# A change to a kernel

A Trainium2 kernel in Tile. Each change is traced through the code before it is run; then its result is given, and at the end why.

## The inputs

From the reference program:

~~~python
D_MODEL = 1024
BATCH = 1
SEQ = 512
DEPTH = 2
MEM_LEN = 256
GRID_W = 64
CHUNK = 128
Q_BLOCK = 128
EPS = 1e-6
GM_GROUPS = 4
GM_GROUP_DIM = 128
GM_WIDTH = GM_GROUPS * GM_GROUP_DIM
HEAD_DIM = 64
N_Q_HEADS = 8
N_KV_HEADS = 2
Q_PER_KV = N_Q_HEADS // N_KV_HEADS
ATT_WIDTH = N_Q_HEADS * HEAD_DIM
KV_WIDTH = N_KV_HEADS * HEAD_DIM
ROPE_THETA = 10000.0
MIX_WIDTH = GM_WIDTH + ATT_WIDTH
IN_WIDTH = 2 * GM_WIDTH + ATT_WIDTH + 2 * KV_WIDTH
SPLITS = (GM_WIDTH, 2 * GM_WIDTH, 2 * GM_WIDTH + ATT_WIDTH, 2 * GM_WIDTH + ATT_WIDTH + KV_WIDTH)
X_HEADS = 4
X_HEAD_DIM = D_MODEL // X_HEADS
N_EXPERTS = 16
EC_FACTOR = 2
EXPERT_FF = 1024
PLE_DIM = 256
N_EVEN = (DEPTH + 1) // 2
N_ODD = DEPTH // 2
RWKV_HEADS = 8
RWKV_HEAD_DIM = 64
RWKV_WIDTH = RWKV_HEADS * RWKV_HEAD_DIM
DECAY_RANK = 64
ICLR_RANK = 64
GATE_RANK = 128
RWKV_SHIFT_COLS = 3 * RWKV_WIDTH + DECAY_RANK + ICLR_RANK
RWKV_COLS = RWKV_SHIFT_COLS + GATE_RANK
RWKV_GN_EPS = 64e-5
HYENA_COLS = 3 * HYENA_WIDTH
def setup_inputs(seed=0):
    out = dict(first_inputs(seed))
    for name, value in second_inputs(seed + 1).items():
        if name != "x":
            out[name + "_2"] = value
    return out
def setup_inputs(seed=0):
    import zlib
    import numpy as np
    out = dict(_drawn_inputs(seed))
    spreads = {}
    factors = {'xattn_norm_g': 4.101,
     'mem_norm_g': 3.825,
     'rwkv_w_up_2': 2.758,
     'rwkv_a0_2': 6.008,
     'rwkv_ln_w_2': 8.0,
     'rwkv_ln_b_2': 8.0,
     'hy_f_freq_2': 2.73,
     'na_norm_2': 8.0,
     'na_q_g_2': 8.0,
     'na_k_g_2': 8.0,
     'na_rpb_2': 8.0,
     'ffn_norm_2': 4.071,
     'ffn_conv_b_2': 4.104,
     'ple_norm_2': 150.154}
    for name, (base, spread) in spreads.items():
        noise = np.random.default_rng([zlib.crc32(name.encode()), seed]).standard_normal(out[name].shape)
        drawn = base * np.exp(spread * noise) if base else spread * noise
        out[name] = jnp.asarray(drawn.astype(out[name].dtype))
    for name, factor in factors.items():
        out[name] = (out[name] * factor).astype(out[name].dtype)
    return out
~~~

## The kernel

This version passes the check below. Parts that the changes do not touch are left out, as marked.

~~~python
import math
from contextlib import ExitStack, contextmanager, nullcontext
import numpy as np
import concourse.bass as bass
import concourse.tile as tile
from concourse import mybir
from concourse.masks import make_identity
F32 = mybir.dt.float32
F32R = mybir.dt.float32r
I32 = mybir.dt.int32
AF = mybir.ActivationFunctionType
OP = mybir.AluOpType
AX = mybir.AxisListType
PSUM = bass.MemoryType.PSUM
P = 128
L = 512
D = 1024
KT = D // P
TT = L // P
EPS = 1e-6
W = 256
# ... lines 22 to 41 left out
def prepare(f):
# ... lines 43 to 72 left out
    mk = []
    for j in (0, 1, 3):
        c = 16 * j + cq
        cs = np.clip(c - 8, 0, 48)
        col = 16 * j - 8 + fr_
# ... lines 78 to 137 left out
class Kern:
    def __init__(self, tc, ctx, d):
# ... lines 140 to 143 left out
        self.dram = ctx.enter_context(tc.tile_pool(name="dram", bufs=1, space=bass.MemoryType.DRAM))
# ... lines 145 to 149 left out
        self.ident = self.const.tile([P, P], F32, name="ident")
# ... lines 151 to 155 left out
    def pool(self, name, bufs=1, side=None, **kw):
        return self.tc.tile_pool(name=name, bufs=bufs, side=side, reuse_waits="tile", **kw)
    @contextmanager
    def base(self, name, xsrc, slots=8):
# ... lines 160 to 196 left out
    def bank(self, tag):
        return self.ps.tile([P, 512], F32, name=tag, tag=tag, bufs=self.banks[tag])
# ... lines 199 to 206 left out
    def split(self, hi, lo, src, scale=None):
# ... lines 208 to 214 left out
    def weight(self, src, kt=KT, w=W):
        nc = self.nc
        n = -(-kt * w // 1024)
        hi = self.wsp.tile([P, kt, w], F32R, name="whi", tag="whi")
        lo = self.wsp.tile([P, kt, w], F32R, name="wlo", tag="wlo")
        for i in range(n):
            sl = slice(i * kt // n, (i + 1) * kt // n)
            raw = self.wraw.tile([P, kt // n, w], F32, name="wraw", tag="wraw")
# ... lines 223 to 229 left out
        nc.tensor.matmul(out, st[0], mv[0], start=first, stop=False)
        nc.tensor.matmul(out, st[0], mv[1], start=False, stop=False)
        self.last = nc.tensor.matmul(out, st[1], mv[0], start=False, stop=last).ins
    def x_split(self, g, src=None, kt=KT):
        src = self.xT if src is None else src
        hi = self.xs.tile([P, kt, L], F32R, name="xhi", tag="xhi", bufs=1)
        lo = self.xs.tile([P, kt, L], F32R, name="xlo", tag="xlo", bufs=1)
# ... lines 237 to 248 left out
        ps = self.sm()
# ... lines 250 to 264 left out
        self.perm, self.router, self.waiting, self.n_seen = perm, router, [], 0
# ... lines 266 to 283 left out
        nc, ps = self.nc, self.acc
# ... lines 285 to 295 left out
        self.waiting = []
# ... lines 297 to 329 left out
        ps = (bank or self.sm)()
# ... lines 331 to 340 left out
        ps = self.mm()[:, 0:n]
# ... lines 342 to 345 left out
    def linear_m(self, wsrc, tiles, x, evict, kt=KT):
# ... lines 347 to 358 left out
        ps = self.mm()
# ... lines 360 to 375 left out
    def mix(self, l):
        nc, tc, d = self.nc, self.tc, self.d
        with self.pool(f"mix{l}", 1) as pool, self.pool(f"mixt{l}", 2) as tp:
# ... lines 379 to 391 left out
            for i, s in ((0, 0.125), (1, 1.0)):
                A = pool.tile([P, TT, 32, 2], F32, name=f"ropeA{i}")
                B = pool.tile([P, TT, 32, 2], F32, name=f"ropeB{i}")
# ... lines 395 to 420 left out
            for h0, h1 in ((8, 10), (0, 8)):
# ... lines 422 to 429 left out
                A, B = tabs[0 if h0 == 0 else 1]
                for t in range(TT):
                    q = qk[:, t, h0:h1, :]
                    t1 = tp.tile([P, n, 64], F32, name="rt1", tag="ut", bufs=4)
# ... lines 434 to 459 left out
            def ev_u(m, ps):
                t1 = tp.tile([P, L], F32, name="ut", tag="ut", bufs=4)
# ... lines 462 to 472 left out
            for g in range(4):
# ... lines 474 to 477 left out
                t1 = tp.tile([P, TT, P], F32, name="gmt", tag="ut", bufs=4)
# ... lines 479 to 507 left out
            for b, src in ((0, uT), (1, atT)):
                _, bc = self.stats(src, 4, 512)
# ... lines 510 to 526 left out
        ps = self.tp()
# ... lines 528 to 534 left out
    def mem_kv(self, l, lean=False):
        nc, d = self.nc, self.d
        with self.pool(f"memw{l}", 2, side="right") as wsp, self.pool(f"memr{l}", 2 if lean else 4, side="right") as ring, \
                self.pool(f"mem{l}", side="right") as pool, self.pool(f"memt{l}", 2, side="right") as tp:
            env = dict(wsp=wsp, wraw=ring, **(self.aside() if lean else {}))
            with self.using(**env):
# ... lines 541 to 546 left out
                nxt = self.weight(d["xa_kv"][l, 0])
            yield
            kd = self.dram.tile([P, KT, 256], F32, name=f"kd{l}")
            vd = self.dram.tile([P, 2, D], F32, name=f"vd{l}")
# ... lines 551 to 558 left out
            for c in range(8):
                w = nxt
                for s in range(2):
                    with self.using(**env):
                        if s == 0 and c < 7:
                            nxt = self.weight(d["xa_kv"][l, c + 1])
# ... lines 565 to 572 left out
    def xattn(self, l):
        nc, tc, d = self.nc, self.tc, self.d
        with self.pool(f"xa{l}", 1) as pool, self.pool(f"xat{l}", 2) as tp:
# ... lines 576 to 586 left out
            def ev_q(m, ps):
                t1 = self.tmp.tile([P, L], F32, name="qt", tag="sq")
# ... lines 589 to 627 left out
    def moe(self, l, fill):
        nc, tc, d = self.nc, self.tc, self.d
        E, S = 16, 64
# ... lines 631 to 686 left out
                slot = rp.tile(shp, F32, name="slot")
# ... lines 688 to 802 left out
    def ffn(self, i):
        nc, tc, d = self.nc, self.tc, self.d
        with self.pool(f"ffn{i}", 1) as pool, self.pool(f"ffnt{i}", 2) as tp:
            x = self.x_split(f"ffn_g{i}")
            self.norms()
            def conv(m, ps, acc):
                us = tp.tile([P, L], F32, name="us", tag="us")
# ... lines 810 to 841 left out
    def ple(self, i):
        nc, tc, d = self.nc, self.tc, self.d
        with self.pool(f"ple{i}", 1) as pool, self.pool(f"plet{i}", 2) as tp:
# ... lines 845 to 856 left out
            def ev(m, ps):
                t1 = tp.tile([P, L], F32, name="pg", tag="pg")
# ... lines 859 to 869 left out
                self.add_x(m, t1)
# ... lines 871 to 874 left out
    def na(self):
        nc, tc, d = self.nc, self.tc, self.d
        with self.pool("na", 1) as pool:
            hi = self.xs.tile([P, KT, L], F32R, name="xhi", tag="xhi", bufs=1)
            lo = self.xs.tile([P, KT, L], F32R, name="xlo", tag="xlo", bufs=1)
            for k in range(KT):
                g = self.vec("na_g", k)
                src = self.by_col(self.xT[:, k, :])
                h = hi[:, k, :].rearrange("p (c r) -> p c r", r=8)
                nc.scalar.activation(h, src, AF.Copy, scale=g)
                nc.vector.scalar_tensor_tensor(lo[:, k, :].rearrange("p (c r) -> p c r", r=8), src, g, h.bitcast(F32),
# ... lines 886 to 889 left out
            def ev(c, t, ps):
# ... lines 891 to 894 left out
                else:
                    sl = slice((c - 8) * W, (c - 7) * W)
                    up = slice(0, 64) if t == 0 else slice(64, P)
# ... lines 898 to 910 left out
            with self.weights("na0"):
                self.linear_tm(d["na_w"], range(8), (hi, lo), ev)
                for i in range(2):
                    ss = pool.tile([P, TT, 16], F32, name=f"nass{i}")
                    rinv = pool.tile([P, TT, 16], F32, name=f"nari{i}")
                    for t in range(TT):
                        for hh in range(2):
                            sq = self.tmp.tile([P, 8, 64], F32, name="nasq", tag="sq")
                            nc.scalar.activation(sq, qk[i][:, t, hh * 8:hh * 8 + 8, :], AF.Square)
                            nc.vector.tensor_reduce(ss[:, t, hh * 8:hh * 8 + 8], sq, axis=AX.X, op=OP.add)
# ... lines 921 to 924 left out
                    for t in range(TT):
                        eng = nc.vector if t % 2 else nc.gpsimd
                        eng.tensor_tensor(qk[i][:, t], qk[i][:, t], rinv[:, t].unsqueeze(2).to_broadcast([P, 16, 64]), op=OP.mult)
                self.linear_tm(d["na_w"], range(8, 12), (hi, lo), ev)
            with self.pool("naa", 1) as ap, self.pool("nat", 2) as tp:
                kz = [[ap.tile([P, 2, L], F32R, name=f"nakz{b}{i}") for i in range(2)] for b in range(2)]
                for b in range(2):
                    for i in range(2):
                        for e in range(2):
                            half = slice(64, P) if e == 0 else slice(0, 64)
                            nc.gpsimd.memset(kz[b][i][half, e, :].bitcast(F32), 0.0)
                oh = self.xs.tile([P, KT, L], F32R, name="xhi", tag="xhi", bufs=1)
                ol = self.xs.tile([P, KT, L], F32R, name="xlo", tag="xlo", bufs=1)
                def prep(pr):
                    hs = slice(2 * pr, 2 * pr + 2)
                    ps = self.fl()
                    for t in range(TT):
                        nc.tensor.transpose(ps[:, t * P:(t + 1) * P], qk[1][:, t, hs, :].rearrange("p a c -> p (a c)"), self.ident)
                    kh, kl = kz[pr % 2]
                    for e in range(2):
                        r = slice(e * 64, e * 64 + 64)
                        self.split(kh[r, e, :], kl[r, e, :], ps[r, :], self.vec("na_kg", 0)[r])
                    ps = self.fl()
                    for t in range(TT):
                        nc.tensor.transpose(ps[:, t * P:(t + 1) * P], qk[0][:, t, hs, :].rearrange("p a c -> p (a c)"), self.ident)
# ... lines 950 to 953 left out
                nxt = prep(0)
                for pr in range(8):
                    hs = slice(2 * pr, 2 * pr + 2)
                    qh, ql, kh, kl = nxt
                    if pr < 7:
                        nxt = prep(pr + 1)
                    po = self.sm()
                    sums = tp.tile([P, TT, 2], F32, name="nasm", tag="nasm")
                    for j in range(TT):
# ... lines 963 to 965 left out
                        nc.tensor.matmul(s, sel, mask[:, (0, 1, 1, 2)[j], f0 * 8:f0 * 8 + n].unsqueeze(1).to_broadcast([16, 2, n]),
# ... lines 967 to 970 left out
                        nc.vector.tensor_tensor(pe, s, bias[:, hs, f0 * 8:f0 * 8 + n], op=OP.add)
                        nm = tp.tile([P, 2], F32, name="nanm", tag="nanm", bufs=4)
                        nc.vector.tensor_reduce(nm, pe, axis=AX.X, op=OP.max, negate=True)
# ... lines 974 to 979 left out
                        for ci, (a, b, _) in enumerate(pieces):
                            for e in range(2):
                                nc.tensor.transpose(tps[0:b - a, ci, e, :], pe[:, e, a:b], self.ident)
                        cp = nc.vector.tensor_copy if j == 1 else nc.scalar.copy
                        if n == 256:
                            cp(PT, tps)
                        else:
                            for ci, (a, b, _) in enumerate(pieces):
                                cp(PT[0:b - a, ci], tps[0:b - a, ci])
                        for e in range(2):
                            h = 2 * pr + e
                            for ci, (a, b, vi) in enumerate(pieces):
                                nc.tensor.matmul(po[:, j * P + e * 64:j * P + e * 64 + 64], PT[0:b - a, ci, e, :],
                                                 vs[0:b - a, vi, h * 64:h * 64 + 64], start=(ci == 0), stop=(ci == 1))
                    nc.vector.reciprocal(sums, sums)
                    o = tp.tile([P, TT, 2, 64], F32, name="nao", tag="nape", bufs=3)
                    nc.vector.tensor_tensor(o, po.rearrange("p (t e c) -> p t e c", t=TT, e=2),
                                            sums.unsqueeze(3).to_broadcast([P, TT, 2, 64]), op=OP.mult)
                    ps = self.sm()
                    for t in range(TT):
                        nc.tensor.transpose(ps[:, t * P:(t + 1) * P], o[:, t].rearrange("p e c -> p (e c)"), self.ident)
# ... lines 1001 to 1008 left out
    def mix2_begin(self, late, xd):
        nc = self.nc
        self.xs = late.enter_context(self.pool("xs0", side="right"))
# ... lines 1012 to 1014 left out
        self.rbc = self.xs.tile([P, L], F32, name="rbc")
        nc.scalar.copy(self.rbc, bc)
# ... lines 1017 to 1019 left out
    def mix2(self, x, late):
        nc, tc, d = self.nc, self.tc, self.d
        H = 64
        yd = self.dram.tile([2, 4, P, L], F32, name="yd")
        hd = self.dram.tile([8, P, L], F32, name="hd")
        ad = self.dram.tile([4, P, L], F32, name="ad")
        with self.pool("m2c") as pool, self.pool("m2r", 2) as self.wraw, \
                self.psum("m2", mm=2, ea=2, iv=2, st=1, py=1):
            hp = 0
            rw = Rwkv(self, pool, ad)
            zd = rw.zd = self.dram.tile([12, P, L], F32, name="zd")
            with self.pool("m2w", 2, side="right") as self.wsp, self.pool("m2h", 2, side="right") as tp:
# ... lines 1032 to 1038 stand in the diff
                    nc.scalar.activation(acc, us, AF.Identity, bias=self.vec("hb", j), scale=w[1])
                    nc.vector.scalar_tensor_tensor(acc[:, 1:L], us[:, 0:L - 1], w[0], acc[:, 1:L], op0=OP.mult, op1=OP.add)
                    nc.vector.scalar_tensor_tensor(acc[:, 0:L - 1], us[:, 1:L], w[2], acc[:, 0:L - 1], op0=OP.mult, op1=OP.add)
                    if j < 4:
                        nc.sync.dma_start(hd[j], acc)
                    elif j < 8:
                        s1[j - 4] = acc
                    else:
# ... lines 1047 to 1053 stand in the diff
                rw.begin()
                for _ in rw.elementwise(0):
                    pass
                rw.values(0)
                rw.products(0)
                rw.inverse(0)
# ... lines 1060 to 1101 stand in the diff
                        nc.tensor.transpose(ps[:, t * P:(t + 1) * P], sT[:, t * P:(t + 1) * P], self.ident)
# ... lines 1103 to 1109 stand in the diff
                        fh, fl = self.weight(d["four"][ft, part], TT, P)
                        for k in range(TT):
# ... lines 1112 to 1118 stand in the diff
                        nc.vector.tensor_copy(re[0:1, 1, :], t1[0:1, 1, :])
                        nc.vector.memset(t1[0:1, :, :], 0.0)
                    nc.vector.tensor_tensor(re[:, 0, :], re[:, 0, :], t1[:, 1, :], op=OP.subtract)
                    nc.vector.tensor_tensor(re[:, 1, :], re[:, 1, :], t1[:, 0, :], op=OP.add)
                    for part in range(2):
                        nc.sync.dma_start(yd[part, ft, :, cs], re[:, part, :])
    def mix2_end(self, hd, yd, ad):
        nc, d = self.nc, self.d
        with self.pool("m2o") as pool, self.weights("m2o"), self.pool("m2ot", 2) as tp:
            hi = pool.tile([P, KT, L], F32R, name="chi")
            lo = pool.tile([P, KT, L], F32R, name="clo")
            with self.pool("m2y") as yp:
                Yf = [yp.tile([P, 8, L], F32R, name=f"Yf{i}") for i in range(2)]
                for part in range(2):
                    for k in range(0, 4, 2):
                        raw = self.wraw.tile([P, 2, L], F32, name="yraw", tag="wraw")
                        nc.sync.dma_start(raw, yd[part, k:k + 2].rearrange("k p c -> p k c"))
                        sl = slice(4 * part + k, 4 * part + k + 2)
                        self.split(Yf[0][:, sl, :], Yf[1][:, sl, :], raw)
                g = [self.weight(d["ifour"][h]) for h in range(2)]
                for ct in range(4):
                    xs = tp.tile([P, 2, L], F32, name="xs2", tag="xs2")
                    nc.sync.dma_start(xs[:, 0], hd[ct])
                    nc.sync.dma_start(xs[:, 1], hd[4 + ct])
                    nc.scalar.activation(xs[:, 1], xs[:, 1], AF.Copy, scale=self.vec("hbias", ct))
                    sl = slice(ct * P, (ct + 1) * P)
                    ps = self.mm()
                    for h in range(2):
                        for k in range(KT):
                            self.mm3(ps[:, h * W:(h + 1) * W], (Yf[0][:, k, sl], Yf[1][:, k, sl]),
                                     (g[h][0][:, k, :], g[h][1][:, k, :]), k == 0, k == KT - 1)
                    nc.vector.scalar_tensor_tensor(xs[:, 1], ps, self.rn[:, ct:ct + 1], xs[:, 1], op0=OP.mult, op1=OP.add)
                    nc.vector.tensor_tensor(xs[:, 1], xs[:, 1], xs[:, 0], op=OP.mult)
                    if self.dbg:
                        nc.vector.tensor_copy(self.xT[:, 4 + ct, :], xs[:, 1])
                    self.split(hi[:, 4 + ct, :], lo[:, 4 + ct, :], xs[:, 1])
            for k in range(4):
# ... lines 1156 to 1159 left out
                self.split(hi[:, k, :], lo[:, k, :], a)
# ... lines 1161 to 1163 left out
            self.linear_fm(d["mx_o"], range(4), (hi, lo), self.add_x)
    def hyena_kernel(self):
# ... lines 1166 to 1168 left out
        with self.pool("hkw", 2, side="right") as wsp, self.pool("hkr", 2, side="right") as ring, \
                self.pool("hk", side="right") as pool, self.pool("hkt", 2, side="right") as tp:
            env = dict(wsp=wsp, wraw=ring, **self.aside())
# ... lines 1172 to 1196 left out
            hp = [pool.tile([P, TT, 512], F32R, name=f"hp{i}") for i in range(2)]
            hm = [pool.tile([P, TT, 512], F32R, name=f"hm{i}") for i in range(2)]
            acc = pool.tile([P, 512], F32, name="hsum")
            for t in range(TT):
                dec = ring.tile([P, 512], F32, name="dec", tag="wraw")
# ... lines 1202 to 1214 left out
                for pair, op in ((hp, OP.add), (hm, OP.subtract)):
# ... lines 1216 to 1219 left out
            with self.using(**env):
                nxt = self.weight(d["four"][0, 0], TT, P)
# ... lines 1222 to 1227 left out
            for ft in range(4):
                for part, ker in enumerate((hp, hm)):
                    fh, fl = nxt
                    with self.using(**env):
                        if (ft, part) != (3, 1):
                            nxt = self.weight(d["four"][ft + part, 1 - part], TT, P)
# ... lines 1234 to 1237 left out
                    nc.scalar.copy(o, ps)
                    if part == 1 and ft == 0:
                        ps = self.fl()
                        for k in range(TT):
                            self.mm3(ps[0:1, :], (fh[:, k, 0:1], fl[:, k, 0:1]), (hp[0][:, k, :], hp[1][:, k, :]), k == 0, k == TT - 1)
                        nc.scalar.copy(o[0:1, :], ps[0:1, :])
                    nc.scalar.dma_start(self.cd[:, part, ft, :], o)
                    yield
class Rwkv:
    def __init__(self, K, pool, ad):
        self.K, self.pool, self.ad = K, pool, ad
        nc, d = K.nc, K.d
        H = 64
        t = lambda name, shape, dt=F32: pool.tile([P] + shape, dt, name=name)
        self.amask = t("amask", [2, 192])
        nc.scalar.dma_start(self.amask, d["amask"])
        self.lmask = t("lmask", [2, H], I32)
        nc.scalar.dma_start(self.lmask, d["lmask"])
        self.rst = t("rst", [L])
        nc.scalar.dma_start(self.rst, d["rst"].partition_broadcast(P))
        self.bones = t("bones", [P])
        nc.scalar.dma_start(self.bones, d["bones"])
        self.hsel = pool.tile([2, P], F32, name="hsel")
        nc.scalar.dma_start(self.hsel, d["hsel"])
        self.I2 = t("I2", [H])
        for e in range(2):
            hs = slice(e * H, e * H + H)
            nc.vector.tensor_copy(self.I2[hs, :], K.ident[hs, hs])
        self.omu = t("omu", [26])
# ... lines 1267 to 1287 stand in the diff
        return self.K.bank("ea")
    def iv(self):
        return self.K.bank("iv")
    def st(self):
        return self.K.bank("st")
    def ev(self, m, ps):
        K, nc = self.K, self.K.nc
        if m == 13:
            nc.vector.tensor_tensor(self.gd, ps, K.rbc, op=OP.mult)
# ... lines 1297 to 1299 left out
        nc.vector.tensor_tensor(z, ps, K.rbc, op=OP.mult)
        self.z[m] = z
    def shifted(self, out, z, dr, col):
        K, nc = self.K, self.K.nc
        m = K.vec("mu", 13 * dr + col)
        nc.scalar.activation(out, z, AF.Copy, scale=self.omu[:, 13 * dr + col:13 * dr + col + 1])
# ... lines 1306 to 1308 left out
            nc.vector.scalar_tensor_tensor(out[:, 0:L - 1], z[:, 1:L], m, out[:, 0:L - 1], op0=OP.mult, op1=OP.add)
    def begin(self):
        nc = self.K.nc
        for dr in range(2):
            self.shifted(self.wad[dr], self.z[12], dr, 12)
            nc.scalar.activation(self.wad[dr][0:64, :], self.wad[dr][0:64, :], AF.Tanh)
    def elementwise(self, pr):
        K, nc, d = self.K, self.K.nc, self.K.d
        c0 = math.exp(-0.5)
# ... lines 1318 to 1325 stand in the diff
                self.z[m] = self.pool.tile([P, L], F32, name="z", tag="z", bufs=3)
                nc.sync.dma_start(self.z[m], self.zd[m])
        zk, zr, zv = self.z[4 + pr], self.z[pr], self.z[8 + pr]
        bon = self.bons[pr] = t_("bon", bufs=2)
        for dr in range(2):
            psw = self.ea()
            nc.tensor.matmul(psw, lora[0:H, dr, :], self.wad[dr][0:H, :], start=True, stop=True)
            psa = self.ea()
            nc.tensor.matmul(psa, lora[H:P, dr, :], self.wad[dr][H:P, :], start=True, stop=True)
# ... lines 1335 to 1337 left out
            kd, rd, vd = t_("kd"), t_("rd"), t_("vd", bufs=2)
            self.shifted(kd, zk, dr, 4 + pr)
            self.shifted(rd, zr, dr, pr)
            self.shifted(vd, zv, dr, 8 + pr)
            sq = t_("t1")
            nc.scalar.activation(sq, kd, AF.Square, scale=K.vec("k_k", pr))
            ps = self.ea()
# ... lines 1345 to 1349 left out
            ps = self.ea()
            for t in range(TT):
                nc.tensor.transpose(ps[0:2, t * P:(t + 1) * P], kn[:, 2 * t:2 * t + 2], K.ident)
            knT = self.pool.tile([2, L], F32, name="knT", tag="ce", bufs=1)
            nc.scalar.copy(knT, ps[0:2, :])
            ps = self.ea()
            nc.tensor.matmul(ps, self.hsel, knT, start=True, stop=True)
            kk = t_("kk")
            nc.vector.scalar_tensor_tensor(kk, kd, K.vec("k_k", pr), ps, op0=OP.mult, op1=OP.mult)
            ks = t_("t1")
            nc.scalar.activation(ks, a, AF.Identity, bias=self.oka[:, pr:pr + 1], scale=K.vec("k_a", pr))
            nc.vector.tensor_tensor(kd, kd, ks, op=OP.mult)
            ci, ce = t_("ci"), t_("ce")
            nc.vector.tensor_tensor_scan(ci, self.rst, sg, initial=0.0, op0=OP.mult, op1=OP.add)
            tot = self.tile("tot", [8], 2)
            nc.vector.tensor_copy(tot, ch(ci)[:, :, H - 1])
            nc.scalar.activation(PC[:, dr, :], tot, AF.Exp, scale=-c0)
            if dr == 0:
                nc.vector.tensor_tensor(ce, ci, sg, op=OP.subtract)
            else:
                nc.vector.tensor_tensor(ch(ce), tot.unsqueeze(2).to_broadcast([P, 8, H]), ch(ci), op=OP.subtract)
                nc.vector.tensor_tensor(ci, ce, sg, op=OP.add)
            pi = t_("t1")
            nc.scalar.activation(pi, ci, AF.Exp, scale=-c0)
            nc.scalar.activation(ce, ce, AF.Exp, scale=-c0)
            nc.scalar.activation(ci, ci, AF.Exp, scale=c0)
            yield
# ... lines 1377 to 1385 stand in the diff
            if dr == 0:
                nc.vector.tensor_tensor(bon, ps, vd, op=OP.mult)
            else:
                nc.vector.tensor_tensor(rd, ps, vd, op=OP.mult)
# ... lines 1390 to 1441 stand in the diff
        flat = lambda x: x.rearrange("u e b s t -> (u e b) (s t)")
        Dn, Dr, R, W = (self.tile(n, [256]) for n in ("Dn", "Dr", "R", "W"))
        sq = lambda x: x.rearrange("p (s t) -> p s t", s=16)
        nc.sync.dma_start(Dn[0:H], flat(sc)[0:H])
        nc.sync.dma_start(Dr[H:P], flat(sc)[H:P])
        nc.gpsimd.tensor_copy(sq(Dn[H:P]), Dr[H:P].rearrange("p (s t) -> p t s", s=16))
        nc.gpsimd.memset(R, 0.0)
        nc.gpsimd.memset(R[:, 0:256:17], 1.0)
        nv, rv = sq(Dn), sq(R)
        for s in range(15):
            n, w = s + 1, 15 - s
            o = W[:, 0:n * w].rearrange("p (r t) -> p r t", r=n)
            nc.gpsimd.tensor_tensor(o, rv[:, 0:n, s].unsqueeze(2).to_broadcast([P, n, w]),
                                    nv[:, s, n:16].unsqueeze(1).to_broadcast([P, n, w]), op=OP.mult)
# ... lines 1456 to 1460 left out
        XQ = self.tile("XQ", [2, 8, H])
        X = XQ
        Q = self.tile("Q", [2, 8, H])
        nc.gpsimd.memset(M, 0.0)
        Mf = M.rearrange("p d c t -> p (d c) t")
        for e in range(2):
            for b in range(4):
                r0 = e * H + b * 16
                nc.sync.dma_start(Mf[r0:r0 + 16, :, b * 16:b * 16 + 16], sm[:, e, b].rearrange("u s t -> s u t"))
        f2 = lambda T: T.rearrange("p d c t -> p (d c t)")
        nc.vector.transpose(f2(X), f2(M))
        def prod(dr, lhs, rhs):
            ps = self.iv()
# ... lines 1474 to 1485 stand in the diff
        Q2 = self.tile("Q", [2, 8, B])
        for dr in range(2):
            i, o = (0, B) if dr == 0 else (B, 0)
            for c in range(8):
# ... lines 1490 to 1496 stand in the diff
            for e in range(2):
                rs = slice(e * H + o, e * H + o + B)
                nc.scalar.copy(Q2[rs, dr], ps[rs, dr * 256:dr * 256 + 256].rearrange("p (c t) -> p c t", t=B))
        ps = self.iv()
        for dr in range(2):
            i, o = (B, 0) if dr == 0 else (0, B)
            for c in range(8):
                for e in range(2):
                    r = e * H
                    nc.tensor.matmul(ps[r + o:r + o + B, (dr * 8 + c) * B:(dr * 8 + c + 1) * B],
                                     Q2[r + i:r + i + B, dr, c, :], M[r + i:r + i + B, dr, c, i:i + B],
                                     start=True, stop=True, tile_position=(r + i, r + o))
        for dr in range(2):
            i, o = (B, 0) if dr == 0 else (0, B)
# ... lines 1511 to 1581 stand in the diff
        Y = self.Y
        mean, var = self.tile("ymean", [8], 2), self.tile("yvar", [8], 2)
        nc.vector.tensor_reduce(mean, Y, axis=AX.X, op=OP.add)
        nc.vector.tensor_scalar(mean, mean, 1.0 / H, None, op0=OP.mult)
        nc.vector.tensor_tensor(Y, Y, mean.unsqueeze(2).to_broadcast([P, 8, H]), op=OP.subtract)
        sq = self.tile("ysq")
        nc.scalar.activation(sq, Y.rearrange("p c v -> p (c v)"), AF.Square)
        nc.vector.tensor_reduce(var, sq.rearrange("p (c v) -> p c v", v=H), axis=AX.X, op=OP.add)
        nc.vector.tensor_scalar(var, var, 1.0 / H, 64e-5, op0=OP.mult, op1=OP.add)
        nc.gpsimd.tensor_tensor(var, var, K.mhalf, op=OP.pow)
        nc.vector.tensor_tensor(Y, Y, var.unsqueeze(2).to_broadcast([P, 8, H]), op=OP.mult)
        ps = self.st()
        for c in range(8):
            for e in range(2):
                hs = slice(e * H, e * H + H)
                nc.tensor.matmul(ps[hs, c * H:(c + 1) * H], Y[hs, c, :], self.I2[hs, :], start=True, stop=True)
        o = self.tile("ysq")
        nc.scalar.activation(o, ps, AF.Identity, bias=K.vec("ln_b", pr), scale=K.vec("ln_w", pr))
        nc.vector.tensor_tensor(o, o, self.bons[pr], op=OP.add)
        gup = self.tile("gup", [P])
        nc.sync.dma_start(gup, K.d["g_up"][:, pr * P:(pr + 1) * P])
        ps = self.st()
        nc.tensor.matmul(ps, gup, self.gd, start=True, stop=True)
        nc.vector.tensor_tensor(o, o, ps, op=OP.mult)
        nc.sync.dma_start(self.ad[pr], o)
def body(tc, stop=None, start=None, **d):
    with ExitStack() as ctx:
        K = Kern(tc, ctx, d)
# ... lines 1610 to 1612 left out
        done = [start is None]
        K.dbg = stop == 'dbg'
        def run(name, fn):
# ... lines 1616 to 1620 left out
            return done[0] is None
# ... lines 1622 to 1624 left out
        def first():
            K.kv = {}
            for _ in K.mem_kv(0):
                pass
# ... lines 1629 to 1663 left out
def kernel(**inputs):
    import concourse.bacc as bacc
    from concourse.bass_utils import run_bass_kernel_spmd
    arrays = prepare({k: np.asarray(v) for k, v in inputs.items()})
# ... lines 1668 to 1675 left out
~~~

## The check

Each version is built for the chip and then run in the instruction-level simulator with its race detector on. The run must end, and the outputs must be finite and agree with the reference within bounds. A version can fail by a data race, a semaphore race, a deadlock, NaN or inf, wrong values, a read of memory that it has not written, or a refusal by the build. The simulator fills memory that was never written with NaN and refuses most reads of bytes that still belong to an earlier tile. Tile gives a tile its slot at its first write; tiles of one tag take their slots in the order in which the code first writes them, while other ready work may be reordered; a deadlock over slots is found when the kernel is built. The race detector takes semaphore waits and drains, with what follows from them, as order. Queue order serves between TensorE's matmuls and transposes, except in the row-tile case below; on another engine it does not order a compute instruction's write after an earlier compute instruction's read, whatever the distance. It also counts as data races, when nothing orders them, two engines on one PSUM bank and 32-partition quadrant, reads included; two matmuls from different row tiles of one tiling mode into one bank and quadrant; and two Pool instructions in which different Q7 cores both read or both write the same 16 partitions, the cores being counted from each operand's start partition. A wait on an engine's compute instruction covers its earlier compute instructions. Most reads of SBUF or PSUM bytes last written under another tensor's name are refused, padding included.

## Change 1, to the kernel above

~~~diff
--- before.py
+++ after.py
@@ -1032,7 +1032,7 @@
                 s1 = {}
                 def ev(m, ps):
                     j = m - 14
-                    us = tp.tile([P, L], F32, name="us", tag="us")
+                    us = tp.tile([P, L], F32, name="us", tag="us", bufs=1)
                     nc.vector.tensor_tensor(us, ps, self.rbc, op=OP.mult)
                     w = [self.vec("hw", 12 * i + j) for i in range(3)]
                     acc = tp.tile([P, L], F32, name="hva", tag="hva")
@@ -1047,7 +1047,7 @@
                         nc.vector.tensor_tensor(acc, s1[j - 8], acc, op=OP.mult)
                         nc.sync.dma_start(hd[j - 4], acc)
                 def ev_z(m, ps):
-                    us = tp.tile([P, L], F32, name="us", tag="us")
+                    us = tp.tile([P, L], F32, name="us", tag="us", bufs=1)
                     nc.vector.tensor_tensor(us, ps, self.rbc, op=OP.mult)
                     nc.sync.dma_start(zd[m], us)
                 self.linear_m(d["mx_w"], (12, 13, 4, 0, 8), x, rw.ev)
@@ -1060,42 +1060,46 @@
                 self.linear_m(d["mx_w"], (5, 1, 9), x, ev_z)
                 for _ in rw.elementwise(1):
                     pass
+                rw.prepare(0)
+                rw.chain(0)
                 rw.values(1)
-                with tc.high_priority(offset=hp):
-                    rw.chain(0)
                 rw.finish(0)
+                rw.products(1)
                 self.linear_m(d["mx_w"], (6, 2, 10, 7, 3, 11), x, ev_z)
+                rw.inverse(1)
+                for _ in rw.elementwise(2):
+                    pass
                 self.linear_m(d["mx_w"], [m for j in range(4) for m in (18 + j, 22 + j, 14 + j)], x, ev)
-                nxt = rw.elementwise(2)
-                next(nxt)
             late.close()
             with self.pool("m2b", side="right") as pb:
                 rw.sets.append(rw.room(pb))
-                for pr in range(1, 4):
-                    rw.products(pr)
-                    if pr < 3:
-                        for _ in nxt:
-                            pass
-                    rw.inverse(pr)
-                    with tc.high_priority(offset=hp):
-                        rw.chain(pr)
-                    if pr < 3:
-                        rw.values(pr + 1)
-                    rw.finish(pr)
-                    if pr < 2:
-                        nxt = rw.elementwise(pr + 2)
-                        next(nxt)
-                self.hyena_fourier(hd, yd)
+                rw.products(2)
+                rw.prepare(1)
+                rw.chain(1)
+                rw.values(2)
+                rw.finish(1)
+                for _ in rw.elementwise(3):
+                    pass
+                rw.inverse(2)
+                rw.products(3)
+                rw.prepare(2)
+                rw.chain(2)
+                rw.values(3)
+                rw.finish(2)
+                rw.inverse(3)
+                rw.prepare(3)
+                rw.chain(3)
+                rw.finish(3)
+                self.hyena_fourier(hd, yd, pool)
         return hd, yd, ad
-    def hyena_fourier(self, hd, yd):
+    def hyena_fourier(self, hd, yd, rp):
         nc, d = self.nc, self.d
-        with self.pool("hyf", side="right") as pool, self.pool("hyt", 2, side="right") as tp, \
-                self.pool("hyw", 1, side="right") as self.wsp:
+        with self.pool("hyf", side="right") as pool, self.pool("hyw", 1, side="right") as self.wsp:
             for hc in range(2):
                 st = [pool.tile([P, TT, W], F32R, name=f"st{i}", tag=f"st{i}") for i in range(2)]
                 cs = slice(hc * W, hc * W + W)
                 for ct in range(2):
-                    sT = tp.tile([P, L], F32, name="sT", tag="sT", bufs=1)
+                    sT = self.wraw.tile([P, L], F32, name="sT", tag="wraw")
                     nc.sync.dma_start(sT, hd[4 + 2 * hc + ct])
                     ps = self.mm()
                     for t in range(TT):
@@ -1103,7 +1107,7 @@
                     src = ps.rearrange("p (t c) -> p t c", t=TT)
                     self.split(st[0][:, :, ct * P:(ct + 1) * P], st[1][:, :, ct * P:(ct + 1) * P], src)
                 for ft in range(4):
-                    CD = tp.tile([P, 2, W], F32, name="CD", tag="CD")
+                    CD = self.wraw.tile([P, 2, W], F32, name="CD", tag="wraw")
                     nc.sync.dma_start(CD, self.cd[:, :, ft, cs])
                     pp = self.mm()
                     for part in range(2):
@@ -1112,7 +1116,7 @@
                             self.mm3(pp[:, part * W:part * W + W], (fh[:, k, :], fl[:, k, :]), (st[0][:, k, :], st[1][:, k, :]),
                                      k == 0, k == TT - 1)
                     A, B = (pp[:, part * W:part * W + W].unsqueeze(1).to_broadcast([P, 2, W]) for part in range(2))
-                    re, t1 = (tp.tile([P, 2, W], F32, name=n, tag=n, bufs=b) for n, b in (("fre", 2), ("ft1", 1)))
+                    re, t1 = (rp.tile([P, 2, W], F32, name=n, tag="z", bufs=3) for n in ("fre", "ft1"))
                     nc.vector.tensor_tensor(re, A, CD, op=OP.mult)
                     nc.vector.tensor_tensor(t1, B, CD, op=OP.mult)
                     if ft == 0:
@@ -1267,21 +1271,23 @@
         nc.vector.tensor_scalar(self.omu, K.vec("mu"), -1.0, 1.0, op0=OP.mult, op1=OP.add)
         self.oka = t("oka", [4])
         nc.vector.tensor_scalar(self.oka, K.vec("k_a"), -1.0, 1.0, op0=OP.mult, op1=OP.add)
-        self.AR = t("AR", [2, 8, 128])
+        self.AR = t("AR", [2, 8, 192])
         self.BK = t("BK", [2, 8, 128])
-        self.SVs = [t(f"SV{i}", [2, 8, 2, H]) for i in range(2)]
+        self.SV = t("SV", [2, 8, 2, H])
+        self.S = t("S", [2, 8, H])
         self.sets = [self.room(pool)]
         self.Y = t("Y", [8, H])
         self.gd = t("gd", [L])
         self.wad = [t(f"wad{i}", [L]) for i in range(2)]
         self.z = {}
-        self.PCs, self.bons, self.vds = {}, {}, {}
+        self.bons, self.vds = {}, {}
     def room(self, pool):
         n = len(self.sets) if hasattr(self, "sets") else 0
         t = lambda name, shape: pool.tile([P] + shape, F32, name=f"{name}{n}")
-        return (t("GS", [2, 2, 8, 192]),
-                t("BT", [2, 8, 128]),
-                t("M", [2, 8, 64]))
+        return (t("AB", [2, 2, 8, 192]),
+                t("M", [2, 8, 64]),
+                t("AG", [2, 8, 128]),
+                t("HF", [2, 8, 128]))
     def tile(self, name, shape=None, bufs=1):
         return self.pool.tile([P] + (shape or [L]), F32, name=name, tag=name, bufs=bufs)
     def ea(self):
@@ -1318,8 +1324,8 @@
         H = 64
         ch = lambda ap: ap.rearrange("p (c t) -> p c t", t=H)
         t_ = self.tile
-        PC = self.PCs[pr] = self.tile("PC", [2, 8], 2)
-        lora = self.tile("lora", [2, P], 2)
+        PC = self.tile("PC", [2, 8])
+        lora = self.tile("lora", [2, P])
         nc.sync.dma_start(lora, d["lora"][:, :, pr * P:(pr + 1) * P])
         for m in (4 + pr, pr, 8 + pr):
             if m not in self.z:
@@ -1377,9 +1383,14 @@
             AR, BK = self.AR[:, dr], self.BK[:, dr]
             nc.vector.tensor_tensor(AR[:, :, 0:H], ch(ce), ch(kk), op=OP.mult)
             nc.vector.tensor_tensor(AR[:, :, H:P], ch(rd), ch(pi), op=OP.mult)
+            nc.gpsimd.tensor_tensor(AR[:, :, P:], self.I2.unsqueeze(1).to_broadcast([P, 8, H]),
+                                    PC[:, dr, :].unsqueeze(2).to_broadcast([P, 8, H]), op=OP.mult)
             nc.vector.scalar_tensor_tensor(kk, kk, -1.0, a, op0=OP.mult, op1=OP.mult)
-            nc.vector.tensor_tensor(BK[:, :, 0:H], ch(kk), ch(ci), op=OP.mult)
-            nc.vector.tensor_tensor(BK[:, :, H:P], ch(kd), ch(ci), op=OP.mult)
+            for e in range(2):
+                hs = slice(e * H, e * H + H)
+                b, k = slice(e * H, e * H + H), slice((1 - e) * H, (1 - e) * H + H)
+                nc.vector.tensor_tensor(BK[hs, :, b], ch(kk)[hs], ch(ci)[hs], op=OP.mult)
+                nc.vector.tensor_tensor(BK[hs, :, k], ch(kd)[hs], ch(ci)[hs], op=OP.mult)
             nc.vector.scalar_tensor_tensor(rd, rd, K.vec("r_k", pr), kd, op0=OP.mult, op1=OP.mult)
             ps = self.ea()
             nc.tensor.matmul(ps, self.bones, rd, start=True, stop=True)
@@ -1390,52 +1401,46 @@
                 nc.vector.tensor_tensor(bon, bon, rd, op=OP.add)
             self.vds[pr, dr] = vd
             yield
+    es = [(e, slice(e * 64, e * 64 + 64), slice((1 - e) * 64, (1 - e) * 64 + 64)) for e in range(2)]
     def values(self, pr):
-        K, nc = self.K, self.K.nc
-        H = 64
-        SV = self.SVs[pr % 2]
+        nc = self.K.nc
         for dr in range(2):
             vd = self.vds[pr, dr]
             ps = self.ea()
-            for t in range(TT):
-                nc.tensor.transpose(ps[:, t * P:(t + 1) * P], vd[:, t * P:(t + 1) * P], K.ident)
-            pv = ps.rearrange("p (t e c) -> p t e c", t=TT, e=2)
-            SVc = SV[:, dr].rearrange("p (t two) e c -> p t two e c", two=2)
-            for par in range(2):
-                for e in range(2):
-                    nc.scalar.copy(SVc[(1 - e) * H:(1 - e) * H + H, :, par, e, :], pv[par * H:par * H + H, :, e, :])
+            for c in range(8):
+                cs = slice(c * 64, c * 64 + 64)
+                for e, hs, os in self.es:
+                    nc.tensor.matmul(ps[os, cs], vd[hs, cs], self.I2[hs], start=True, stop=True)
+            for e, hs, os in self.es:
+                nc.scalar.copy(self.SV[os, dr, :, e, :], ps[os].rearrange("p (c v) -> p c v", c=8))
     def products(self, pr):
         K, nc = self.K, self.K.nc
-        G, B, _ = self.sets[pr % 2]
+        AB, _, AG, HF = self.sets[int(pr == 2)]
         H = 64
-        for e in range(2):
-            hs = slice(e * H, e * H + H)
-            nc.gpsimd.tensor_copy(G[hs, e, :, :, 128:192].rearrange("p d c t -> p (d c) t"),
-                                  self.I2[hs].unsqueeze(1).to_broadcast([H, 16, H]))
         for dr in range(2):
-            for e in range(2):
-                hs, os = slice(e * H, e * H + H), slice((1 - e) * H, (1 - e) * H + H)
-                GS, BT = G[:, e, dr], B[:, dr]
-                nc.scalar.copy(GS[hs, :, 0:128], self.AR[hs, dr])
-                for c2 in range(0, 8, 2):
+            for c2 in range(0, 8, 2):
+                cs = slice(c2, c2 + 2)
+                for e, hs, os in self.es:
                     ps = self.ea()
                     for cc in range(2):
-                        nc.tensor.matmul(ps[:, cc * 192:(cc + 1) * 192], self.BK[hs, dr, c2 + cc, :], GS[hs, c2 + cc, :],
+                        nc.tensor.matmul(ps[:, cc * 192:(cc + 1) * 192], self.BK[hs, dr, c2 + cc, :], self.AR[hs, dr, c2 + cc, :],
                                          start=True, stop=True)
-                    ps = ps[:, 0:384].rearrange("p (c x) -> p c x", c=2)
-                    mk = self.amask[:, dr, :].unsqueeze(1).to_broadcast([P, 2, 192])
-                    cs = slice(c2, c2 + 2)
-                    nc.vector.tensor_tensor(BT[hs, cs], ps[0:H, :, 0:128], mk[0:H, :, 0:128], op=OP.mult)
-                    nc.vector.tensor_tensor(GS[os, cs], ps[H:P], mk[H:P], op=OP.mult)
-                    nc.scalar.copy(GS[hs, cs, 128:192], ps[0:H, :, 128:192])
+                    nc.vector.tensor_tensor(AB[:, e, dr, cs], ps[:, 0:384].rearrange("p (c x) -> p c x", c=2),
+                                            self.amask[:, dr, :].unsqueeze(1).to_broadcast([P, 2, 192]), op=OP.mult)
+            ps = self.ea()
+            for c in range(8):
+                for e, hs, os in self.es:
+                    nc.tensor.matmul(ps[hs, c * H:(c + 1) * H], self.AR[hs, dr, c, 0:H], self.I2[hs], start=True, stop=True)
+            nc.scalar.copy(AG[:, dr, :, 0:H], ps.rearrange("p (c k) -> p c k", c=8))
+            nc.scalar.copy(HF[:, dr], self.AR[:, dr, :, H:])
     def inverse(self, pr):
         K, nc = self.K, self.K.nc
         H = 64
         sc = K.dram.tile([16, 2, 4, 16, 16], F32, name=f"sc{pr}")
         sm = K.dram.tile([16, 2, 4, 16, 16], F32, name=f"sm{pr}")
-        _, BT, M = self.sets[pr % 2]
-        N = BT.rearrange("p d c x -> p (d c) x")
+        AB, M, _, _ = self.sets[int(pr == 2)]
         for e in range(2):
+            N = AB[:, e].rearrange("p d c x -> p (d c) x")
             for b in range(4):
                 r0 = e * H + b * 16
                 nc.sync.dma_start(sc[:, e, b].rearrange("u s t -> s u t"), N[r0:r0 + 16, :, b * 16:b * 16 + 16])
@@ -1474,12 +1479,12 @@
             for c in range(8):
                 for e in range(2):
                     hs = slice(e * H, e * H + H)
-                    nc.tensor.matmul(ps[hs, c * H:(c + 1) * H], lhs[hs, dr, c, 0:H], rhs[hs, dr, c, 0:H], start=True, stop=True)
+                    nc.tensor.matmul(ps[hs, c * H:(c + 1) * H], lhs(e)[hs, dr, c, 0:H], rhs[hs, dr, c, 0:H], start=True, stop=True)
             return ps.rearrange("p (c t) -> p c t", t=H)
         for dr in range(2):
-            nc.scalar.copy(Q[:, dr], prod(dr, BT, X))
+            nc.scalar.copy(Q[:, dr], prod(dr, lambda e: AB[:, e], X))
         for dr in range(2):
-            nc.vector.copy_predicated(M[:, dr], self.lmask[:, dr, :].unsqueeze(1).to_broadcast([P, 8, H]), prod(dr, Q, M))
+            nc.vector.copy_predicated(M[:, dr], self.lmask[:, dr, :].unsqueeze(1).to_broadcast([P, 8, H]), prod(dr, lambda e: Q, M))
         nc.vector.transpose(f2(X), f2(M))
         B = 32
         ps = self.iv()
@@ -1490,7 +1495,7 @@
                 for e in range(2):
                     r = e * H
                     nc.tensor.matmul(ps[r + o:r + o + B, (dr * 8 + c) * B:(dr * 8 + c + 1) * B],
-                                     BT[r + i:r + i + B, dr, c, o:o + B], X[r + i:r + i + B, dr, c, i:i + B],
+                                     AB[r + i:r + i + B, e, dr, c, o:o + B], X[r + i:r + i + B, dr, c, i:i + B],
                                      start=True, stop=True, tile_position=(r + i, r + o))
         for dr in range(2):
             o = B if dr == 0 else 0
@@ -1511,71 +1516,69 @@
             for e in range(2):
                 rs = slice(e * H + o, e * H + o + B)
                 nc.scalar.copy(M[rs, dr, :, i:i + B], ps[rs, dr * 256:dr * 256 + 256].rearrange("p (c t) -> p c t", t=B))
+    def prepare(self, pr):
+        K, nc = self.K, self.K.nc
+        AB, M, AG, HF = self.sets[int(pr == 2)]
+        SV, H = self.SV, 64
+        v8 = lambda ps: ps.rearrange("p (c x) -> p c x", c=8)
+        v4 = lambda ps: ps.rearrange("p (c x) -> p c x", c=4)
+        for dr in range(2):
+            ps = self.iv()
+            for c in range(8):
+                for e, hs, os in self.es:
+                    nc.tensor.matmul(ps[hs, c * H:(c + 1) * H], AB[os, e, dr, c, 0:H], SV[os, dr, c, e, :], start=True, stop=True)
+            nc.scalar.copy(AG[:, dr, :, H:], v8(ps))
+        for dr in range(2):
+            for c4 in range(0, 8, 4):
+                cs = slice(c4, c4 + 4)
+                ps = self.iv()
+                for c in range(4):
+                    for e, hs, os in self.es:
+                        nc.tensor.matmul(ps[hs, c * P:(c + 1) * P], M[hs, dr, c4 + c, :], AG[hs, dr, c4 + c, :], start=True, stop=True)
+                nc.vector.tensor_copy(AG[:, dr, cs, 0:H], v4(ps)[:, :, 0:H])
+                for e, hs, os in self.es:
+                    nc.scalar.copy(SV[hs, dr, cs, e, :], v4(ps)[hs, :, H:])
+        for dr in range(2):
+            for c4 in range(0, 8, 4):
+                cs = slice(c4, c4 + 4)
+                ps = self.iv()
+                for c in range(4):
+                    for e, hs, os in self.es:
+                        nc.tensor.matmul(ps[hs, c * P:(c + 1) * P], AG[hs, dr, c4 + c, 0:H], AB[hs, e, dr, c4 + c, H:], start=True, stop=True)
+                nc.vector.tensor_tensor(HF[:, dr, cs], HF[:, dr, cs], v4(ps), op=OP.add)
     def chain(self, pr):
         K, nc = self.K, self.K.nc
         H = 64
-        es = [(e, slice(e * H, e * H + H)) for e in range(2)]
-        def pick(t, c, swap=False):
-            a, b = t[:, 0, c], t[:, 1, 7 - c]
-            if swap:
-                a, b = b, a
-            step = b.offset - a.offset
-            assert step > 0
-            return bass.AP(a.tensor, a.offset, [a.ap[0], [step, 2]] + list(a.ap[1:]))
-        SV, Y, PC = self.SVs[pr % 2], self.Y, self.PCs[pr]
-        GS, BT, M = self.sets[pr % 2]
-        for e, hs in es:
+        AB, _, _, HF = self.sets[int(pr == 2)]
+        S, SV = self.S, self.SV
+        for st in range(7):
+            ps = self.st()
             for dr in range(2):
-                nc.gpsimd.memset(SV[hs, dr, 7 * dr, e, :], 0.0)
-        ST = None
-        for st in range(8):
-            c_of = (st, 7 - st)
-            col = (lambda dr: dr * H) if st < 4 else (lambda dr: (1 - dr) * H)
-            two = lambda ap: ap.rearrange("p (d v) -> p d v", d=2)
-            bank = self.st()
-            px, pu, pss = (bank[:, i * P:(i + 1) * P] for i in range(3))
-            py = K.bank("py")
-            for dr in range(2):
-                for e, hs in es:
-                    nc.tensor.matmul(px[hs, dr * H:dr * H + H], GS[:, e, dr, c_of[dr], 0:H], SV[:, dr, c_of[dr], e, :],
-                                     start=True, stop=True)
-            for dr in range(2):
-                for e, hs in es:
-                    nc.tensor.matmul(py[hs, col(dr):col(dr) + H], GS[:, e, dr, c_of[dr], H:P], SV[:, dr, c_of[dr], e, :],
-                                     start=(dr == 0), stop=False, skip_group_check=True)
-            xs = self.tile("xc", [2, H], 2)
-            nc.vector.tensor_copy(xs, two(px[:, 0:P]))
-            for dr in range(2):
-                for e, hs in es:
-                    nc.tensor.matmul(pu[hs, dr * H:dr * H + H], M[hs, dr, c_of[dr], :], xs[hs, dr, :], start=True, stop=True)
-            for e, hs in es:
-                nc.vector.tensor_copy(pick(SV[hs, :, :, e, :], st), two(pu[hs, 0:P]))
-            if st < 7:
+                c = (st, 7 - st)[dr]
+                for e, hs, os in self.es:
+                    nc.tensor.matmul(ps[hs, dr * H:dr * H + H], AB[:, e, dr, c, P:], SV[:, dr, c, e, :], start=(dr == 0),
+                                     stop=(st == 0 and dr == 1), skip_group_check=True)
+            if st:
                 for dr in range(2):
-                    for e, hs in es:
-                        nc.tensor.matmul(pss[hs, dr * H:dr * H + H], GS[:, e, dr, c_of[dr], 128:192], SV[:, dr, c_of[dr], e, :],
-                                         start=True, stop=True)
-                new = self.tile("ST", [2, H], 2)
-                pc = pick(PC, st).unsqueeze(2).to_broadcast([P, 2, H])
-                if ST is None:
-                    nc.vector.tensor_tensor(new, two(pss[:, 0:P]), pc, op=OP.mult)
-                else:
-                    nc.vector.tensor_tensor(new, two(pss[:, 0:P]), ST, op=OP.add)
-                    nc.vector.tensor_tensor(new, new, pc, op=OP.mult)
-                ST = new
-                for e, hs in es:
-                    nc.scalar.copy(pick(SV[hs, :, :, e, :], st + 1), new[hs])
-            for dr in range(2):
-                for e, hs in es:
-                    nc.tensor.matmul(py[hs, col(dr):col(dr) + H], BT[hs, dr, c_of[dr], H:P], SV[hs, dr, c_of[dr], e, :],
-                                     start=False, stop=(dr == 1), skip_group_check=True)
-            lo, hi = min(c_of), max(c_of)
-            a, b = Y[:, lo], Y[:, hi]
-            yv = bass.AP(a.tensor, a.offset, [a.ap[0], [b.offset - a.offset, 2]] + list(a.ap[1:]))
-            if st < 4:
-                nc.scalar.copy(yv, two(py[:, 0:P]))
-            else:
-                nc.vector.tensor_tensor(yv, yv, two(py[:, 0:P]), op=OP.add)
+                    c = (st, 7 - st)[dr]
+                    for e, hs, os in self.es:
+                        nc.tensor.matmul(ps[hs, dr * H:dr * H + H], HF[hs, dr, c, H:], S[hs, dr, c, :], start=False,
+                                         stop=(dr == 1), skip_group_check=True)
+            a, b = S[:, 0, st + 1], S[:, 1, 6 - st]
+            new = bass.AP(a.tensor, a.offset, [a.ap[0], [b.offset - a.offset, 2]] + list(a.ap[1:]))
+            nc.vector.tensor_copy(new, ps[:, 0:P].rearrange("p (d v) -> p d v", d=2))
+        ps = self.iv()
+        for dr in range(2):
+            for c in range(8):
+                for e, hs, os in self.es:
+                    nc.tensor.matmul(ps[hs, c * H:(c + 1) * H], AB[:, e, dr, c, H:P], SV[:, dr, c, e, :],
+                                     start=(dr == 0 and c == 0), stop=False, skip_group_check=True)
+        for dr in range(2):
+            for c in (range(1, 8) if dr == 0 else range(6, -1, -1)):
+                for e, hs, os in self.es:
+                    nc.tensor.matmul(ps[hs, c * H:(c + 1) * H], HF[hs, dr, c, 0:H], S[hs, dr, c, :], start=False,
+                                     stop=(dr == 1 and c == 0), skip_group_check=True)
+        nc.scalar.copy(self.Y, ps.rearrange("p (c v) -> p c v", c=8))
     def finish(self, pr):
         K, nc = self.K, self.K.nc
         H = 64
~~~

### Trace

1. Inventory in diff order.
- `us` in `ev` and `ev_z`: tag "us" in `m2h` goes to one slot.
- Schedule in `mix2`: `prepare` added, calls reordered, high-priority blocks gone, second set used for pair 2 only.
- `hyena_fourier`: pool `hyt` removed; `sT`, `CD` move to tag "wraw", and `re`, `t1` to tag "z" of `m2c`.
- `Rwkv.__init__` and `room`: AR 128 to 192 columns, one SV, new S, set = AB, M, AG, HF.
- `elementwise`: PC and lora one slot; AR[:, :, P:] = diag(PC) on Pool; BK halves swapped for e=1.
- `values`, `products`, `inverse`, `prepare`, `chain`: new matmul layouts over banks ea, iv, st; py unused.

2. Slot "us". `ev` writes us, reads it three times, then the next m takes it. `ev_z` writes it and a DMA reads it. Every accessor precedes the next first write, so one slot only serialises. Both sites give bufs=1.

3. Sets. `self.sets[int(pr == 2)]`: pairs 0, 1, 3 use set 0. Order: products(0), inverse(0), prepare(0), chain(0), products(1), inverse(1); then products(2) in set 1, prepare(1), chain(1), inverse(2), products(3) in set 0, after chain(1). No pair's AB or M is overwritten before its chain. Set 1 is appended before products(2).

4. AR and BK are single. elementwise(1) follows products(0), elementwise(2) follows products(1), elementwise(3) follows products(2). Does anything later read AR? `prepare` reads HF, AG and AB only. Closed.

5. vd and bon, two slots each. values(1) precedes elementwise(2); values(2) precedes elementwise(3). bons[0] is read in finish(0) before elementwise(2) writes bons[2]; bons[1] is read in finish(1) before elementwise(3). No slot cycle. PC is read only inside its own `elementwise`, so one slot serves. z tiles come from `zd`: rows 6, 2, 10, 7, 3, 11 are written by `ev_z` before elementwise(2).

6. Rows of BK and SV. e=0: b in columns 0:64, k in 64:128. e=1: b in 64:128, k in 0:64. After the product, AB[:, e] has b on rows hs and k on rows os. `values` gives ps[os, cs] = vd[hs, cs] transposed, copied to SV[os, dr, :, e]: v beside k. `prepare` writes SV[hs, ..., e] = u beside b. All of SV is written before `chain` reads it.

7. Mask. The old code multiplied rows 0:H by mask columns 0:128 and copied columns 128:192 unmasked; rows H:P used all 192. Now mask rows 0:H also scale columns 128:192, and rows 0:64 hold k when e=1. The builder of amask is left out. The recurrence wants one strict and one inclusive triangle for both b and k, and ones in the last block; rows H:P must already hold ones there. A different upper half would give wrong values; no printed line shows one.

8. Algebra. Old: x = A·S + Ak·v, u = M^T x, new S = PC(S + b·u + k·v). `products`: AG[0:H] = AR[..., 0:H] transposed, [t, key]. First loop of `prepare`: AG[H:] = AB[os, e, .., 0:H]^T SV[os] = Ak·v. Second: M^T times both, the left half back to AG, the right to SV[hs]. Third: HF += AG[0:H]^T · AB[hs, e, .., H:], on top of [r·pi | diag PC]. Then HF[0:H]^T S is the state's part of Y and HF[H:]^T S its part of the next state. AB's last block carries PC because AR's last block is I2·PC. This agrees with the old recursion. In AB's last block, large exp(+ci) values in BK meet only their own PC, so they stay bounded there.

9. Chain by hand. st=0: c=(0,7); S[0,1] and S[1,6] written. st=1: c=(1,6), reads exactly those. st=6: c=(6,1), writes S[0,7] and S[1,0]; the step is 512+(0-7)·64 = 64 elements, positive. The Y loops read S[0,1..7] and S[1,6..0], all written. Chunks 0 and 7 have zero initial state and are skipped. No unwritten S.

10. Written bits. In `chain` st bank: dr=0 has start, clearing the bank on hs's quadrants; dr=1 columns have clear bits and overwrite; HF·S adds. Y bank: the start is at dr=0, c=0 once per e; c=1..7 overwrite; dr=1 and HF add. e=1 touches quadrants 2, 3 only. Could the start matmul be passed by another? They share a bank and one queue, and matmuls run in program order.

11. Row tiles. `values`: rows 0:64 to partitions 64:128, rows 64:128 to 0:64; different quadrants. `prepare` first loop crosses likewise; the others stay in hs. `products` gives each e its own ea bank. In `chain`, K=128 matmuls precede K=64 ones into the same quadrants, which are different tiling modes; K=64 row tiles 0 and 64 land in different quadrants. The tile position follows from the operands' start partitions, as the Trainium skill's TensorE page says, so the crossed case is legal.

12. PSUM readers. In `prepare` VectorE copies v4(ps)[:, :, 0:H] and ScalarE copies v4(ps)[hs, :, H:] from one bank. Unordered, this would be a collision by the skill's PSUM page. Both go through one tile, and Tile serialises two engines on one bank of a tensor. Closed by the dependency tracker.

13. Operands. Pool's new product reads SBUF I2 and PC only. BK writes use kk[hs], ci[hs], same quadrant. HF's add has one PSUM input. The mask product also has one. Widths: 384, 512, 512 fp32, within one bank.

14. `inverse`. N = AB[:, e] over rows e·64+b·16: b rows, strict columns 0:64, as BT had. `lhs(e)[hs, dr, c, 0:H]` and the 32-wide matmul index AB at the same rows. Same values as before.

15. Hyena. CD takes one wraw slot, raw0 the other, raw1 waits for raw0's split, the next CD follows raw1. CD is released by products that need only earlier weights: no cycle. re and t1 are 2048 B like z and are fully written by tensor_tensor before the row-0 edits.

16. Space. m2c: AR +4096, SV -8192, S +4096, set +8192, lora -1024, xc and ST -2048, PC -64: about +5056 B. Phase m2h: us -2048, net about +3 KiB. Phase m2b: second set +8192. In Fourier, hyt -12288: net about +1 KiB; before it, the pairs' phase has +13 KiB but no hyf or hyw. The total cannot be formed from printed lines.

17. Weighing. No certain fault. The riskiest new access is the two-engine read of the iv bank in `prepare`, closed by Tile's bank tracking. What stays open is the hidden upper half of amask and the hidden space total. The forecast is that it passes.

Verdict before the run: it passes the check (chance of passing: 80 in 100).

### Result

The version passed the check.

## Why change 1 passed

A near version deadlocked:

~~~text
DeadlockException: Deadlock detected!
Tile vd_15082 (needed by I-15087, InstActivation from kernel.py::1311) is waiting for a slot of tag 'vd' (without tag= or offset=, a tile's tag is its name) of pool 'm2c' (bufs=2); all of that tag's slots are held by vd_14374, vd_14438.
Tile ea_15454 (needed by I-15455, InstMatmult from kernel.py::1413) is waiting for a slot of tag 'ea' (without tag= or offset=, a tile's tag is its name) of pool 'psm2' (bufs=2); all of that tag's slots are held by ea_15133, ea_15198.
[cut]
~~~

From that version to this one:

~~~diff
--- before.py
+++ after.py
@@ -1075,10 +1075,10 @@
                 rw.sets.append(rw.room(pb))
                 rw.products(2)
-                for _ in rw.elementwise(3):
-                    pass
                 rw.prepare(1)
                 rw.chain(1)
                 rw.values(2)
                 rw.finish(1)
+                for _ in rw.elementwise(3):
+                    pass
                 rw.inverse(2)
                 rw.products(3)
~~~

The place most likely to break was the two-slot tag in `t_("vd", bufs=2)`. `elementwise(2)` fills both slots (dr 0 and 1), and only `values(2)` reads them for the transposed matmuls. `elementwise(3)` needs both slots again. The passing text runs `rw.values(2)` and `rw.finish(1)` first, then `for _ in rw.elementwise(3)`, so the slots can be freed.

The near version moves only that loop, to before `rw.prepare(1)`. Its message shows the result: `vd_15082`, needed by an activation, waits for slots held by `vd_14374` and `vd_14438`. These are likely pair 2's two tiles. `ea_15454`, needed by a matmul, waits for slots held by `ea_15133` and `ea_15198`. This is likely the bank of `values(2)` queued behind those of `elementwise(3)`. Tiles of one tag are first written in code order, so `values(2)` cannot overtake and the cycle closes.

The rule comes from the stated slot order together with the message. The same order also places `finish(1)`, which reads `self.bons[1]`, before the `bon` slots are reused. Pairs 0 and 1 are consumed by `values(0)` and `values(1)` before the slots return.

On a chip. No chip run of this version is shown, and a pass in the simulator leaves that open.

The trace in hindsight. The forecast was right. Step 5 decided it: "values(2) precedes elementwise(3)" is exactly the difference from the near version, though it left out the `ea` queue that closes the cycle.

Step 4 is false in "`prepare` reads HF, AG and AB only": it also reads M and SV. AR is still not read there, so its conclusion holds. Step 11 says too broadly that "`products` gives each e its own ea bank": the transposes of AR into AG put both e into one `ps`, though at `ps[hs]` in different quadrants, so that conclusion holds too. The byte counts of step 16 recount correctly: 5056, 12288 and 960.

Step 7 rested on the left-out builder of amask and step 16 on an unprintable total. The result settles both for this run: the values agree within bounds and the build finds space. It also settles the bank sharing of step 12 in the simulator only.

To carry over. When calls of a software pipeline are reordered over tags with two slots, check for each tag that the last reader of the pair whose slots are to be reused stands in the code before the first write that needs them, and that the reader's own PSUM tag is not queued behind that writer.
